# A change to a kernel

A Trainium2 kernel in Tile. Each change is traced through the code before it is run; then its result is given, and at the end why.

## The inputs

From the reference program:

~~~python
D_MODEL = 1024
BATCH = 1
SEQ = 1024
DEPTH = 1
GRID_W = 64
CTX_LEN = 256
HEAD_DIM = 64
A_HEADS = 4
A_KV_HEADS = 2
A_WIDTH = A_HEADS * HEAD_DIM
A_KV_WIDTH = A_KV_HEADS * HEAD_DIM
HY_WIDTH = 256
HY_ORDER = 2
HY_IN = (HY_ORDER + 1) * HY_WIDTH
HY_BANDS = 16
HY_EMB_DIM = 1 + 2 * HY_BANDS
HY_HIDDEN = 64
HY_FILTER_CH = 2 * HY_ORDER * HY_WIDTH
HY_FAST_DECAY = 0.3
HY_SLOW_DECAY = 1.5
HY_TARGET = 1e-2
D_HEADS = 4
D_VALUE_DIM = 2 * HEAD_DIM
D_WIDTH = D_HEADS * D_VALUE_DIM
D_QK_WIDTH = D_HEADS * 2 * HEAD_DIM
MIX_WIDTH = A_WIDTH + HY_WIDTH + D_WIDTH
IN_SPLITS = (A_WIDTH, A_WIDTH + A_KV_WIDTH, A_WIDTH + 2 * A_KV_WIDTH, A_WIDTH + 2 * A_KV_WIDTH + HY_IN, A_WIDTH + 2 * A_KV_WIDTH + HY_IN + D_QK_WIDTH, A_WIDTH + 2 * A_KV_WIDTH + HY_IN + 2 * D_QK_WIDTH)
IN_WIDTH = A_WIDTH + 2 * A_KV_WIDTH + HY_IN + 2 * D_QK_WIDTH + D_WIDTH
D_FF = 2816
ROPE_THETA = 10000.0
Q_BLOCK = 128
EPS = 1e-6
BLK = 128
NEG_INF = -1e30
SWA_WINDOW = 128
A_Q_HEADS = 4
def setup_inputs(seed=0):
    out = dict(first_inputs(seed))
    for name, value in second_inputs(seed + 1).items():
        if name != "x":
            out[name + "_2"] = value
    return out
def setup_inputs(seed=0):
    import zlib
    import numpy as np
    out = dict(_drawn_inputs(seed))
    spreads = {}
    factors = {'norm1_g': 7.293,
     'norm2_g': 5.349,
     'qn_a': 8.0,
     'kn_a': 8.0,
     'qn_d': 8.0,
     'kn_d': 8.0,
     'lam_q1': 8.0,
     'lam_k1': 8.0,
     'lam_q2': 8.0,
     'lam_k2': 8.0,
     'hy_conv_b': 3.788,
     'hy_fb3': 4.727,
     'hy_freq': 8.0,
     'g_out': 5.864,
     'ffn_conv_b': 8.0,
     'sinks_2': 64.0,
     'rel_bias_2': 7.745,
     'mla_q_norm_2': 8.0,
     'mla_kv_norm_2': 8.0,
     'b_route_group_2': 27.206,
     'b_route_expert_2': 21.636}
    for name, (base, spread) in spreads.items():
        noise = np.random.default_rng([zlib.crc32(name.encode()), seed]).standard_normal(out[name].shape)
        drawn = base * np.exp(spread * noise) if base else spread * noise
        out[name] = jnp.asarray(drawn.astype(out[name].dtype))
    for name, factor in factors.items():
        out[name] = (out[name] * factor).astype(out[name].dtype)
    return out
~~~

## The kernel

This version passes the check below. Parts that the changes do not touch are left out, as marked.

~~~python
import math
from contextlib import ExitStack
from functools import partial
import numpy as np
import concourse.bass as bass
import concourse.tile as tile
from concourse import mybir
from concourse._compat import with_exitstack
F32 = mybir.dt.float32
F32R = mybir.dt.float32r
I32 = mybir.dt.int32
AF = mybir.ActivationFunctionType
OP = mybir.AluOpType
AX = mybir.AxisListType
PSUM = bass.MemoryType.PSUM
DRAM = bass.MemoryType.DRAM
D = 1024
T = 1024
# ... lines 19 to 26 left out
class Kern:
    def __init__(self, ctx, tc, A):
# ... lines 29 to 31 left out
        self.dram = ctx.enter_context(tc.tile_pool(name="scr", bufs=1, space=DRAM))
# ... lines 33 to 60 left out
    def rows(self, p, first, last):
        o, (e, n) = ROWS[first][0], ROWS[last]
        rp = self.A["rowpack"]
        self.row = p.tile([128, e + n - o], F32, name="rows", bufs=1)
        self.nc.sync.dma_start(self.row, bass.AP(tensor=rp.tensor, offset=rp.offset + o, ap=[[0, 128], [1, e + n - o]]))
        self.row0 = o
# ... lines 67 to 74 left out
    def layer_norm(self, p, out, x, gb, parts=1, work=None, apply="svg"):
# ... lines 76 to 89 left out
        nc.scalar.activation(rs, mv[:, 1:2], AF.Sqrt, bias=self.bias(1e-5), scale=1.0 if work is None else 1.0 / D)
        nc.vector.reciprocal(rs, rs)
        if apply == "svg":
            nc.vector.tensor_scalar(nm, mv[:, 0:1], rs, -1.0, op0=OP.mult, op1=OP.mult)
            nc.scalar.activation(out, x, AF.Identity, bias=nm, scale=rs)
# ... lines 95 to 150 left out
class Rms:
# ... lines 152 to 165 left out
    def finish(self, width, eps=EPS):
# ... lines 167 to 169 left out
        k.nc.scalar.activation(r, self.ps[:, 0:self.n], AF.Sqrt, bias=k.bias(eps), scale=1.0 / width)
# ... lines 171 to 194 left out
def project_1(k):
# ... lines 196 to 202 left out
    with ExitStack() as es:
        hp = es.enter_context(tc.tile_pool(reuse_waits="tile", name="hT", bufs=1))
# ... lines 205 to 208 left out
        right = lambda e, name, bufs: e.enter_context(tc.tile_pool(reuse_waits="tile", name=name, bufs=bufs, side="right"))
        F = Filters(k, Fs)
        hyp, wp, mp = right(fs, "hyp1", 2), right(fs, "hyw", 2), right(fs, "fmat", 4)
        with tc.tile_pool(reuse_waits="tile", name="n1", bufs=1) as p, \
                tc.tile_pool(reuse_waits="tile", name="n1p", bufs=2, space=PSUM) as np_:
# ... lines 214 to 217 left out
            def moments(h):
                R.append(Rms(k, p, np_, 512, f"x{h}"))
                hs = slice(h * 512, (h + 1) * 512)
                acc = p.tile([128, 512], F32, name="xacc", bufs=1)
                for c in range(0, 8, 2):
                    xt = hp.tile([128, 2, 512], F32, name="hl", bufs=8)
                    x.tiles[h].append(xt)
                    nc.sync.dma_start(xt, A["xT"][c * 128:(c + 2) * 128, hs].rearrange("(c p) t -> p c t", p=128))
                    sq = p.tile([128, 2, 512], F32, name="xsq", bufs=2)
                    nc.scalar.activation(sq, xt, AF.Square)
# ... lines 228 to 237 left out
            for h in range(2):
                rs = R[h].spread(0, 4)
                hs = slice(h * 512, (h + 1) * 512)
                for c in range(8):
                    z = p.tile([128, 512], F32, name="xz", bufs=3)
                    if c % 2 == 0:
                        hl.tiles[h].append(hp.tile([128, 2, 512], F32R, name="hl", bufs=8))
                    modulate(k, x[:, c, hs], rs, k.a1[:, c, 0:1], k.sh1[:, c, 0:1], hh[:, c, hs], hl[:, c, hs], z,
                             "vg"[c % 2])
        def mixed(chs, g=None, ns=()):
            ns = list(ns)
            for ch in chs:
                for _ in project_hyena(k, ch, hh, hl, wp, hyp, pp):
                    for _ in range(ns.pop(0) if ns else 0):
# ... lines 252 to 278 left out
        vps = [es.enter_context(tc.tile_pool(reuse_waits="tile", name="vsp", bufs=2))]
# ... lines 280 to 282 left out
        mp = qs.enter_context(tc.tile_pool(reuse_waits="tile", name="p1m", bufs=1, space=PSUM, side="right"))
# ... lines 284 to 286 left out
        k.rows(tb, "qn_a", "kn_d")
# ... lines 288 to 298 left out
        def qk(ps, parts, t):
# ... lines 300 to 307 left out
            nc.vector.reduce_sum(st[:, :H], v3(sq), axis=AX.X)
            nc.scalar.activation(st[:, :H], st[:, :H], AF.Sqrt, bias=k.bias(EPS), scale=1.0 / 64)
# ... lines 310 to 357 left out
        def flush(lead):
            while len(waiting) > lead:
                waiting.pop(0)()
        def block(c0, n, tiles, fn, sub=lambda t: 0, w=None):
            wps.append(wps.pop(0))
            wh, wl = w or weights(wps[0], c0, n)
            for t in tiles:
# ... lines 365 to 370 left out
                if f:
                    waiting.append(f)
# ... lines 373 to 394 left out
        vps.append(es.enter_context(tc.tile_pool(reuse_waits="tile", name="vsq", bufs=4)))
# ... lines 396 to 420 left out
def project_hyena(k, ch, hh, hl, wp, p, pp):
    nc = k.nc
    wh = wp.tile([128, 8, 128], F32R, name="hywh")
    wl = wp.tile([128, 8, 128], F32R, name="hywl")
    raw = wp.tile([128, 8, 128], F32, name="hyraw", bufs=1)
# ... lines 426 to 441 left out
    nc.scalar.activation(o, u[:, 1:T + 1], AF.Identity, bias=k.cl("hy_conv_b", ch), scale=w(1))
# ... lines 443 to 458 left out
class Filters:
# ... lines 460 to 471 left out
    def network(self):
        k, p = self.k, self.p
        nc, A = k.nc, k.A
        with k.tc.tile_pool(reuse_waits="tile", name="fnet", bufs=2) as q:
# ... lines 476 to 487 left out
            for layer in range(2):
                for i in range(2):
                    x = q.tile([128, 512], F32, name="fx")
                    for e in range(2):
# ... lines 492 to 498 left out
                        nc.scalar.activation(x[es], ps[:64], AF.Identity, bias=hc[:64, layer:layer + 1],
                                             scale=hc[:64, 2:3])
# ... lines 501 to 510 left out
        nc.scalar.dma_start(self.dl, bass.AP(tensor=a.tensor, offset=a.offset, ap=[[0, 128], [1, 256]]))
    def taps(self, order):
# ... lines 513 to 518 left out
        if order == 0:
            self.ep = self.es.enter_context(k.tc.tile_pool(reuse_waits="tile", name="filE", bufs=1))
        self.E = [[self.ep.tile([128, 4, 2, 256], F32R, name=f"E{i}{x}", bufs=1) for x in "hl"] for i in range(2)]
        for n in range(4):
            sd = []
            for d in range(2):
                ps = pp.tile([128, 512], F32, name="fps")
                dc = p.tile([128, 2, 256], F32, name="dc")
                for e in range(2):
# ... lines 528 to 531 left out
                    nc.scalar.activation(dc[:, e], self.dl, AF.Exp,
                                         scale=self.tcol[:, kind * 4 + n:kind * 4 + n + 1])
# ... lines 534 to 544 left out
                sd.append(s)
            for (eh, el), op in zip(self.E, (OP.add, OP.subtract)):
# ... lines 547 to 561 left out
    def fetch(self, mps, n):
        for _ in range(n):
            kk = self.at % 8
            for i in range(2):
                m = mps[(2 * self.at + i) % len(mps)].tile([128, 2, 4, 128], F32R, name="fm")
                self.k.nc.gpsimd.dma_start(m, self.k.A["dfs"][kk, i].rearrange("p (s n c) -> p s n c", s=2, n=4))
                self.mats.append(m)
            self.at += 1
    def spectra(self, order, mps):
        k, p, pp = self.k, self.p, self.pp
        nc = k.nc
        (Ph, Pl), (Qh, Ql) = self.E
        for kk in range(8):
# ... lines 575 to 578 left out
            for i, (eh, el, e) in enumerate(((Ph, Pl, par), (Qh, Ql, 1 - par))):
                m = self.mats.pop(0)
# ... lines 581 to 585 left out
            for slot in range(3):
                t = p.tile([128, 2, 256], F32, name="dc")[:, 0]
                nc.scalar.activation(t, ps[:, 0:256], AF.Copy, scale=self.kc[:, kk, 2 * slot:2 * slot + 1])
# ... lines 589 to 605 left out
    def load(self, p, names, after=None):
# ... lines 607 to 617 left out
def _hyena(k, H, es):
# ... lines 619 to 621 left out
    mp = es.enter_context(tc.tile_pool(reuse_waits="tile", name="hdft2", bufs=1))
# ... lines 623 to 629 left out
    for order in range(2):
# ... lines 631 to 639 left out
        for c in range(2):
# ... lines 641 to 645 left out
            eo.append((te, to))
# ... lines 647 to 656 left out
        for kk in range(8):
# ... lines 658 to 678 left out
            Y.append((yh, yl))
# ... lines 680 to 682 left out
        for c in range(2):
            cs = slice(c * 128, (c + 1) * 128)
            sb = []
            for sym in range(2):
                ps = pp.tile([128, 512], F32, name="iv")
                ch = []
                for kk in range(8):
# ... lines 690 to 692 left out
                    ch.append((Y[kk][0][:, i, cs], Y[kk][1][:, i, cs], m[0][:, j], m[1][:, j]))
                k.mm3(ps, ch)
                t = p.tile([128, 512], F32, name="ivs")
                nc.scalar.activation(t, ps, AF.Copy, scale=k.rn[:, order * 2 + c:order * 2 + c + 1])
                sb.append(t)
# ... lines 698 to 703 left out
            nxt.append(o)
# ... lines 705 to 710 left out
def attention_1(k, later):
# ... lines 712 to 714 left out
    with ExitStack() as es:
# ... lines 716 to 723 left out
        k.rows(cp, "lam_q1", "lam_k2")
        def factor():
            lam = cp.tile([128, 2], F32, name="lam")
            lt = cp.tile([128, 64], F32, name="lt")
            for i in range(2):
                nc.vector.tensor_mul(lt, k.rw(f"lam_q{i + 1}"), k.rw(f"lam_k{i + 1}"))
                nc.vector.reduce_sum(lam[:, i:i + 1], lt, axis=AX.X)
# ... lines 731 to 735 left out
        def keys(i):
            kh = kp.tile([128, S_], F32R, name="kh")
            kl = kp.tile([128, S_], F32R, name="kl")
            for s, t in ((0, kh), (64, kl)):
                a = k.kT[i, s:s + 64]
                nc.gpsimd.dma_start(t, bass.AP(tensor=a.tensor, offset=a.offset, ap=[[0, 2], [S_, 64], [1, S_]]))
# ... lines 742 to 746 left out
        def soft(q, kh, kl, qb, name):
# ... lines 748 to 750 left out
            for i, (c0, n) in enumerate(((1024, 256), (0, 1024))):
# ... lines 752 to 756 left out
                nc.vector.reduce_max(m[:, i:i + 1], s, axis=AX.X, negate=True)
                S.append((c0, n, s))
# ... lines 759 to 774 left out
        def norm_row(ls, rows):
            ps = yp.tile([128, 512], F32, name="yps")
            for i, l in enumerate(ls):
                nc.vector.reciprocal(l, l)
                nc.tensor.matmul(ps[:rows, 256 + i * 128:256 + (i + 1) * 128], l.to_broadcast([128, rows]), k.ident,
                                 start=True, stop=True)
            r = p.tile([128, 256], F32, name="rl")
            nc.scalar.copy(r[:rows], ps[:rows, 256:512])
            return ps, r
        def pv_a(h, pair, v, PT, ls):
# ... lines 785 to 792 left out
            y = p.tile([128, 256], F32, name="yo")
            nc.vector.tensor_mul(y[:64], ps[:64, 256:512], r[:64])
            nc.sync.dma_start(k.yT[h * 64:(h + 1) * 64, pair * 256:(pair + 1) * 256], y[:64])
        def pv_d(h, pair, v, PT, ls):
# ... lines 797 to 803 left out
            y = p.tile([128, 256], F32, name="yo")
# ... lines 805 to 811 left out
        def score_d(qk, nlam, qb):
# ... lines 813 to 817 left out
            nc.scalar.activation(P1[:, 0:768], P1[:, 0:768], AF.Copy, scale=s)
# ... lines 819 to 821 left out
        def pairs():
            for g in range(2):
# ... lines 824 to 826 left out
                for h in (2 * g, 2 * g + 1):
                    q = queries(h)
                    for pair in range(4):
                        if h == 1 and pair == 0:
                            later(last[0])
                        yield partial(score_a, q, kh, kl), partial(pv_a, h, pair, v), pair
            nlam = factor()
            for h in range(4):
# ... lines 835 to 839 left out
                for pair in range(4):
                    yield partial(score_d, qk, nlam), partial(pv_d, h, pair, (vh, vl)), pair
        ahead(p, pairs(), turn, lambda pair: (NK, "a"), 2)
def modulation_2(k, p, pp, bank, b0, b1, load, queue):
# ... lines 844 to 856 left out
    for b in range(b0, b1):
        acc = p.tile([128, 256], F32, name="m2acc", bufs=2)
        for c in range(8):
# ... lines 860 to 870 left out
            if c == 5 and done:
                turn(*done.pop())
            if c % 2:
                yield
        done.append((b, acc))
    turn(*done.pop())
# ... lines 877 to 889 left out
def split(k, p, src, eng="g", wp=None, bufs=8):
    n = src.shape[1:]
    at = lambda t: t[:, 0:n[0]] if len(n) == 1 else t[:, 0:n[0] * n[1]].rearrange("p (c n) -> p c n", c=n[0])
    raw = at(raw_slot(p))
    wh, wl = (at((wp or p).tile([128, 1024], F32R, name="w", bufs=bufs)) for _ in range(2))
    k.nc.sync.dma_start(raw, src)
    k.hi(wh, raw)
    k.lo(wl, raw, wh, eng)
    return wh, wl
YB = 1
def merge_1(k, x1, act, ring, sp, q):
    nc, tc, A = k.nc, k.tc, k.A
    with ExitStack() as es:
# ... lines 903 to 907 left out
        W = {}
        def weights(cs, eng, wp=None):
            for c in cs:
                W[c] = split(k, ring, A["w_out"][c * 128:(c + 1) * 128], eng, wp)
# ... lines 912 to 939 left out
        for h in range(2):
# ... lines 941 to 945 left out
            for m in range(8):
# ... lines 947 to 950 left out
                k.mm3(ps, [(W[c][0][:, ms], W[c][1][:, ms], act[:, 0, c, hs], act[:, 1, c, hs]) for c in order])
# ... lines 952 to 974 left out
def ffn(k, x1, act, ring, pp):
    nc, tc, A = k.nc, k.tc, k.A
    with ExitStack() as es:
# ... lines 978 to 984 left out
        for g in range(NFF // 2):
            G, W = [], []
            for f in (2 * g, 2 * g + 1):
                wa = split(k, ring, A["w_up"][f])
# ... lines 989 to 995 left out
                nc.scalar.activation(t, a[:, 1:T + 1], AF.Identity, bias=k.cl("ffn_conv_b", f), scale=w(1))
# ... lines 997 to 999 left out
                wv = split(k, ring, A["w_up"][NFF + f])
# ... lines 1001 to 1007 left out
                G.append((gh, gl))
                W.append(split(k, ring, A["w_down"][f * 128:(f + 1) * 128], "g", p, 6))
            last = g == NFF // 2 - 1
            mh = [(m, h) for h in range(2) for m in range(8)] if last else [(m, h) for m in range(8) for h in range(2)]
            for m, h in mh:
                ms, hs = slice(m * 128, (m + 1) * 128), slice(h * 512, (h + 1) * 512)
                ps = pp.tile([128, 512], F32, name="fdn")
                k.mm3(ps, [(W[i][0][:, ms], W[i][1][:, ms], G[i][0][:, hs], G[i][1][:, hs]) for i in range(2)])
# ... lines 1016 to 1023 left out
def bias_rows(k, pp):
    nc, tc, A = k.nc, k.tc, k.A
    k.G = k.dram.tile([16, 384], F32, name="G")
    with tc.tile_pool(reuse_waits="tile", name="br", bufs=1) as p:
        rb = p.tile([32, 16], F32, name="rb")
        nc.sync.dma_start(rb, A["rel_bias"])
        for i, b in enumerate(BANDS):
# ... lines 1031 to 1034 left out
            nc.sync.dma_start(mk, bass.AP(tensor=a.tensor, offset=a.offset + i * 384, ap=[[0, 4], [1, 384]]))
# ... lines 1036 to 1042 left out
def columns(k, ring, c0, n):
    W = []
    m = 1024 // n if 1024 // n in (2, 4, 8) else 2
    for c in range(0, 8, m):
        h, l = split(k, ring, k.A["w_in_2"][c * 128:(c + m) * 128, c0:c0 + n].rearrange("(c p) n -> p c n", p=128))
        W += [(h[:, i], l[:, i]) for i in range(m)]
    return W
def band_values(k, gi, xh, xl, ring, p, pp, tp_):
# ... lines 1051 to 1054 left out
    W = columns(k, ring, vc, n)
    if n == 128:
        for h in range(2):
            ps = pp.tile([128, 512], F32, name="nps")
            hs = slice(h * 512, (h + 1) * 512)
            k.mm3(ps, [(*W[c], xh[:, c, hs], xl[:, c, hs]) for c in range(8)])
# ... lines 1061 to 1074 left out
    for b in range(8):
# ... lines 1076 to 1084 left out
        k.mm3(ps[:, :n], [(*st[c], *W[c]) for c in range(8)])
# ... lines 1086 to 1091 left out
def band_pair(k, gi, jk, xh, xl, ring, kp, pp):
# ... lines 1093 to 1095 left out
    for c0, n, dst in ((kc + jk * 128, 128, K), (qc + jk * 128 * rep, 128 * rep, Q)):
        W = columns(k, ring, c0, n)
        for j in range(n // 128):
# ... lines 1099 to 1104 left out
            for h in range(2):
# ... lines 1106 to 1113 left out
                k.mm3(o, [(W[c][0][:, js], W[c][1][:, js], *rh[c]) for c in range(8)])
# ... lines 1115 to 1127 left out
def band_units(k, gi, jk, QK, V, U, st, Y2, kp, p, sp, tp_, yp):
# ... lines 1129 to 1131 left out
    scale = 64 ** -0.5
    W = 128 if dil == 8 else 256
    c0 = 256 - W
    first = lambda b: b == 0 if dil == 1 else (b % 2 == 0 if dil == 4 else True)
    def scores(h, u, q, kh, kl, B):
# ... lines 1137 to 1140 left out
        n = 512 // W
        for i0 in range(0, 4, n):
            S = sp.tile([128, n, W], F32, name="bS")
            for i in range(i0, i0 + n):
# ... lines 1145 to 1147 left out
                if first(b):
                    o, ks = S[:, i - i0, W - 128:W], slice(b * 128, b * 128 + 128)
                nc.tensor.matmul(o, qs, kh[:, ks], start=True, stop=False)
                nc.tensor.matmul(o, qs, kl[:, ks], start=False, stop=True)
            if W == 256 and first(4 * u + i0):
                parts = ((0, 128), (1, 0))
                for i, w0 in parts:
                    nc.vector.scalar_tensor_tensor(P[:, i0 + i, w0:], S[:, i, w0:], scale, B[:, 255 - w0::-1],
                                                   op0=OP.mult, op1=OP.add)
            else:
                nc.vector.scalar_tensor_tensor(P[:, i0:i0 + n, c0:], S, scale, Br(c0, n), op0=OP.mult, op1=OP.add)
        us = slice(4 * u, 4 * u + 4)
        m, l = st[:, 0, h, us], st[:, 1, h, us]
        nc.vector.reduce_max(m, P[:, :, c0:], axis=AX.X)
# ... lines 1162 to 1172 left out
    def product(h, u, v, P):
# ... lines 1174 to 1176 left out
        if W == 128:
# ... lines 1178 to 1198 left out
        if W == 128:
            todo = [(4 * u + i, 2 * i + 1, 1, i) for i in range(4)]
        else:
            todo = []
            for i in range(-1, 4):
# ... lines 1204 to 1206 left out
                if own and nxt:
                    todo.append((b, 2 * i + 1, 2, i))
                elif own:
                    todo.append((b, 2 * i + 1, 1, i))
                elif nxt:
                    todo.append((b, 0, 1, 0))
# ... lines 1213 to 1226 left out
    for e in range(2):
# ... lines 1228 to 1231 left out
        for r in range(rep):
# ... lines 1233 to 1235 left out
            nc.sync.dma_start(B, bass.AP(tensor=g.tensor, offset=g.offset, ap=[[1, 128], [1, 256]]))
            for u in range(2):
                yield partial(scores, h, u, Q[e * rep + r], kh, kl, B), partial(product, h, u, v)
# ... lines 1239 to 1280 left out
def band_mix(k, U, F, p):
    nc = k.nc
    def rows(g, j, hs):
        f = p.tile([128, 512], F32, name="bmf")
        for e in range(2):
            a = F[g, 2 * j + e, hs]
            nc.sync.dma_start(f[64 * e:64 * e + 64], bass.AP(tensor=a.tensor, offset=a.offset, ap=[[0, 64], [1, 512]]))
        u = p.tile([128, 512], F32, name="bmu")
        nc.sync.dma_start(u, U[g][2 * j:2 * j + 2, :, hs].rearrange("h d t -> (h d) t"))
        nc.vector.tensor_mul(u, u, f)
        return u
    for h in range(2):
        hs = slice(h * 512, (h + 1) * 512)
        for j in range(2):
            nc.sync.dma_start(k.mixT[j * 128:(j + 1) * 128, hs], rows(0, j, hs))
        for j in range(2):
            acc = p.tile([128, 512], F32, name="bma")
            nc.gpsimd.tensor_add(acc, rows(1, j, hs), rows(2, j, hs))
            nc.gpsimd.tensor_add(acc, acc, rows(3, j, hs))
            nc.sync.dma_start(k.mixT[256 + j * 128:256 + (j + 1) * 128, hs], acc)
def bands(k, act, ring, ap, np_, kp, p, ps_, then):
    nc = k.nc
    xh, xl = act[:, 0], act[:, 1]
    U, ST = [], []
    sp, tp_, yp = ps_
    pp = np_[1]
    k.rows(p, "sinks_2", "sinks_2")
# ... lines 1308 to 1312 left out
    for n, (gi, jk) in enumerate(todo):
        if jk == 0:
            U.append(k.dram.tile([4, 64, T], F32, name=f"bU{gi}"))
            st = p.tile([128, 2, 4, 8], F32, name="bst")
        for scores, product in band_units(k, gi, jk, QK.pop((gi, jk)), V[gi], U[gi], st, Y2, kp, p, sp, tp_, yp):
            waiting.append((product, scores()))
# ... lines 1319 to 1321 left out
            if len(waiting) > 1:
                f, P = waiting.pop(0)
                f(P)
        if jk == BANDS[gi][3] // 2 - 1:
            ST.append(band_stats(k, gi, st))
# ... lines 1327 to 1337 left out
def mla_project(k, act, ct, kr, ring, pp):
    nc, tc, A = k.nc, k.tc, k.A
    with tc.tile_pool(reuse_waits="tile", name="mp", bufs=2) as p:
        tab = p.tile([128, 8, 2, 32], F32, name="mtab", bufs=1)
        nc.sync.dma_start(tab, A["rope2"].rearrange("(t p) (s d) -> p t s d", p=128, s=2))
        W = columns(k, ring, 2816, 416)
        for t in range(8):
            sl = slice(t * 128, (t + 1) * 128)
            ps = pp.tile([128, 512], F32, name="fup")[:, 0:416]
            k.mm3(ps, [(act[:, 0, c, sl], act[:, 1, c, sl], *W[c]) for c in range(8)])
# ... lines 1348 to 1350 left out
            for i, (a, b) in enumerate(((0, 256), (256, 384))):
                nc.scalar.activation(sq[:, :b - a], ps[:, a:b], AF.Square, accum_out=st[:, i:i + 1])
                nc.scalar.activation(st[:, i:i + 1], st[:, i:i + 1], AF.Sqrt, bias=k.bias(EPS), scale=1.0 / (b - a))
            nc.vector.reciprocal(st, st)
            for i, (a, b) in enumerate(((0, 256), (256, 384))):
                nc.scalar.activation(n[:, a:b], ps[:, a:b], AF.Copy, scale=st[:, i:i + 1])
# ... lines 1357 to 1366 left out
            for i in range(3):
# ... lines 1368 to 1370 left out
                else:
                    nc.scalar.activation(ct[:, i, sl], tp[:, i], AF.Copy, scale=g)
# ... lines 1373 to 1381 left out
class Latent:
# ... lines 1383 to 1467 left out
    def run(self, es, mix, after):
        k = self.k
        nc, tc = k.nc, k.tc
        scale = 96 ** -0.5
        pool = lambda name, bufs, **kw: es.enter_context(
            tc.tile_pool(reuse_waits="tile", name=name, bufs=bufs, side="right", **kw))
        self.sets.append(pool("ak1", 1))
        p = self.ring = pool("ma", 2)
        sp, yp = pool("mS", 2, space=PSUM), pool("mY", 1, space=PSUM)
        self.tp.append(pool("mT", 1, space=PSUM))
# ... lines 1478 to 1484 left out
        def soft(tiles, h, b):
# ... lines 1486 to 1499 left out
            nc.vector.reduce_max(m, S[:, :n], axis=AX.X)
            nc.vector.tensor_scalar(m, m, -scale, None, op0=OP.mult)
            P = p.tile([128, T], F32, name="mP", bufs=4)
            l = p.tile([128, 1], F32, name="ml", bufs=8)
            nc.scalar.activation(P[:, :n], S[:, :n], AF.Exp, bias=m, scale=scale, accum_out=l)
# ... lines 1505 to 1539 left out
        def pairs():
            nxt = self.first
            for hg in range(8 // HG):
                tiles = nxt
                more = self.heads(hg + 1) if hg + 1 < 8 // HG else None
                for h in range(HG):
                    for pair in range(3, -1, -1):
# ... lines 1547 to 1550 left out
                        if (hg, h, pair) == (8 // HG - 1, 0, 0):
                            self.tp.pop(0)
                            self.left.close()
                            after()
                        yield partial(soft, tiles, h), partial(pv, tiles, hg, h, pair), pair
        ahead(p, pairs(), turn, lambda pair: (8, "m"), 2)
def ahead(p, pairs, turn, chunks, lead):
    waiting, done = [], []
    def step():
        P, l, b, ctx, i = waiting.pop(0)
# ... lines 1561 to 1566 left out
        ctx["ls"].append(l)
        if i == 1:
            done.append(ctx)
    for score, pv, pair in pairs:
        ctx = {"ls": [], "pv": pv}
        for i in range(2):
            b = 2 * pair + i
            P, l = score(b)
            waiting.append((P, l, b, ctx, i))
            if i == 1 and done:
                d = done.pop(0)
# ... lines 1578 to 1584 left out
ALPHA = 2.0 ** 0.25
NX = 15
# ... lines 1587 to 1589 left out
class Merge2:
    def __init__(self, k, es):
        nc, A = k.nc, k.A
        self.k = k
        k.x3r = k.dram.tile([T, D], F32, name="x3r")
        pool = lambda name, **kw: es.enter_context(k.tc.tile_pool(name=name, bufs=1, reuse_waits="tile", **kw))
        wp = pool("w2")
        self.p, self.pp = pool("m2in"), pool("m2p", space=PSUM)
        self.W = []
        for c in range(8):
            raw = self.raw()
            nc.sync.dma_start(raw, A["w_out_2"][c * 128:(c + 1) * 128])
            h, l = (wp.tile([128, D], F32R, name=f"w2{x}{c}") for x in "hl")
            k.hi(h, raw)
            k.lo(l, raw, h)
            self.W.append((h, l))
    def raw(self):
        return self.p.tile([128, D], F32, name="m2raw", bufs=3)
    def run(self, rp, moe):
# ... lines 1609 to 1611 left out
        with ExitStack() as es:
            pool = lambda name, bufs, **kw: es.enter_context(
                tc.tile_pool(name=name, bufs=bufs, reuse_waits="tile", side="right", **kw))
# ... lines 1615 to 1618 left out
            nc.vector.tensor_scalar(aI, k.ident, ALPHA, None, op0=OP.mult)
            gb = p.tile([128, 2, D], F32, name="ln1b", bufs=1)
            r = A["ln1_rows"]
            nc.sync.dma_start(gb, bass.AP(tensor=r.tensor, offset=r.offset, ap=[[0, 128], [D, 2], [1, D]]))
# ... lines 1623 to 1626 left out
            nc.sync.dma_start(br, bass.AP(tensor=r.tensor, offset=r.offset, ap=[[0, 128], [1, 36]]))
            rt = Route(k, rp)
            ends = {3: 4, 6: 3, 7: 1}
            for t in range(8):
# ... lines 1631 to 1643 left out
                ch = [[(mh[:, c], ml[:, c], self.W[c][0][:, hs], self.W[c][1][:, hs]) for c in range(8)] for hs in halves]
# ... lines 1645 to 1652 left out
                nc.sync.dma_start(k.x3r[ts], z)
# ... lines 1654 to 1669 left out
class Route:
    def __init__(self, k, p):
# ... lines 1672 to 1675 left out
        k.iy, k.ix = (c.tile([128, 32 + NX], I32, name=n) for n in ("iy", "ix"))
        k.xe = c.tile([1, 16], I32, name="xe")
        k.nx = c.tile([1, 1], I32, name="nxi")
# ... lines 1679 to 1686 left out
        self.E = self.new(128, 2, 8, 4, 8)
        low = self.E[:, 0, 0:4].rearrange("p t g e -> p (t g e)")
# ... lines 1689 to 1693 left out
        self.before = f32(self.low)[0:32, 0:33]
# ... lines 1695 to 1702 left out
    def first_max(self, x, m, n):
        V = self.k.nc.vector
        mx = self.new(128, m)
        V.reduce_max(mx, x, axis=AX.X)
# ... lines 1707 to 1710 left out
        ix = self.new(128, m)
        V.tensor_reduce(ix, eq, axis=AX.X, op=OP.min)
        V.tensor_scalar(ix, ix, 100.0, None, op0=OP.add)
        V.tensor_tensor(eq, it, ix[:, :, None].to_broadcast([128, m, n]), op=OP.is_equal)
        return mx, ix, eq
    def tokens(self, t0, m):
# ... lines 1717 to 1727 left out
        V.reduce_sum(el, sel.rearrange("p t g e -> p t e g"), axis=AX.X)
# ... lines 1729 to 1732 left out
        for j, o in enumerate((o1, o2)):
            V.tensor_tensor(self.E[:, j, hs], o[:, :, None].to_broadcast([128, m, 4, 8]), ob, op=OP.mult)
        self.later = partial(self.gates, hs, m, g, gm, m1, m2)
        if t0 + m < 8:
            self.later()
    def gates(self, hs, m, g, gm, m1, m2):
# ... lines 1739 to 1744 left out
        V.reduce_sum(pg, ex, axis=AX.X)
# ... lines 1746 to 1759 left out
    def slots(self, t0, m, pp):
# ... lines 1761 to 1763 left out
        E = self.E.rearrange("p j t g e -> p j t (g e)")
        ts = slice(t0, t0 + m)
        OH = self.OH
        V.tensor_add(OH[:, ts], E[:, 0, ts], E[:, 1, ts])
# ... lines 1768 to 1779 left out
        V.tensor_tensor(tmp, E[:, :, ts], pos[:, None].to_broadcast([128, 2, m, 32]), op=OP.mult)
# ... lines 1781 to 1784 left out
        V.reduce_sum(pj, tmp, axis=AX.X)
        self.tiles(tj, pj, 0.0)
        V.scalar_tensor_tensor(pj, tj, -128.0, pj, op0=OP.mult, op1=OP.add)
        for j in range(2):
            V.scalar_tensor_tensor(self.Eo[:, j, ts], tj[:, j, :, None].to_broadcast([128, m, 32]), 0.5, E[:, j, ts],
                                   op0=OP.is_lt, op1=OP.mult)
        for t in range(t0, t0 + m):
            for j in range(2):
# ... lines 1793 to 1795 left out
                self.oh.append(oh)
# ... lines 1797 to 1799 left out
    def indices(self, at, rows):
        k, V = self.k, self.k.nc.vector
        no = self.new(128, at.stop - at.start)
        V.tensor_scalar(no, rows, 0.0, 4096.0, op0=OP.is_equal, op1=OP.mult)
        V.scalar_tensor_tensor(k.iy[:, at], no, -1.0, rows, op0=OP.add, op1=OP.add)
        V.tensor_single_scalar(k.ix[:, at], k.iy[:, at], 1, op=OP.arith_shift_right)
    def extra(self, pp):
# ... lines 1807 to 1809 left out
        E = self.E.rearrange("p j t g e -> p (j t) (g e)")
# ... lines 1811 to 1813 left out
            mm(cn[0:32, 0:1], f32(self.OH)[:, t], k.ones[:, 0:1], start=t == 0, stop=t == 7)
        nx = new(32, 1)
        self.tiles(nx, cn[0:32, 0:1], -1.0)
        xb = pp.tile([128, 64], F32, name="xb")[:, 0:33]
        mm(xb, nx.to_broadcast([32, 128]), self.before, start=True, stop=True)
        xs = new(128, 33)
        V.tensor_copy(xs, xb)
        xj = new(128, 2, 8)
        t16 = tmp.rearrange("p j t e -> p (j t) e")
        V.tensor_tensor(t16, E, xs[:, None, 0:32].to_broadcast([128, 16, 32]), op=OP.mult)
        V.reduce_sum(xj.rearrange("p j t -> p (j t)"), t16, axis=AX.X)
        V.tensor_add(xj, xj, tj)
        V.tensor_scalar(tj, tj, 0.5, 0.0, op0=OP.is_gt, op1=OP.add)
        V.tensor_mul(xj, xj, tj)
        n = NX + NX % 2
        ips = pp.tile([128, 64], F32, name="rps")[:, 0:n]
        ot = self.Eo[:, :, :, 0:n]
        V.tensor_tensor(ot.rearrange("p j t n -> p (j t) n"), iota[:, None, 1:1 + n].to_broadcast([128, 16, n]),
                        xj.rearrange("p j t -> p (j t)")[:, :, None].to_broadcast([128, 16, n]), op=OP.is_equal)
        for t in range(8):
            for j in range(2):
                mm(ips, self.oh[2 * t + j], ot[:, j, t], start=t + j == 0, stop=t + j == 8)
        self.indices(slice(32, 32 + NX), ips[:, 0:NX])
        for tab, i in zip(k.tab, (k.iy, k.ix)):
            nc.sync.dma_start(tab.rearrange("(e p) o -> p (e o)", p=128), i[:, 32:])
        self.later()
        V.tensor_copy(k.nx, xs[0:1, 32:33])
        a = t16[0:1]
        V.tensor_tensor(a, iota[0:1, 0:16, None].to_broadcast([1, 16, 32]),
                        xs[0:1, None, 1:33].to_broadcast([1, 16, 32]), op=OP.is_ge)
        xf = new(1, 16)
        V.reduce_sum(xf, a, axis=AX.X)
        V.tensor_copy(k.xe, xf)
class Weights:
    def __init__(self, k, raw, n):
        self.k, self.slots, self.i, self.q, self.first = k, [raw] * n, 0, [], True
        A = k.A
        self.src = (src for e in range(32) for src in self.chunks(A["w_gu"][e], A["w_dn"][e]))
    @staticmethod
    def chunks(gu, dn):
        return [gu[c * 128:(c + 2) * 128].rearrange("(c p) n -> p c n", p=128) for c in range(0, 8, 2)] + [
            dn[c * 128:(c + 1) * 128] for c in range(2)]
    def load(self, n, after=None):
        for _ in range(n):
            if len(self.q) == len(self.slots):
                return
            src = next(self.src, None)
            if src is None:
                return
            p = self.slots[self.i % len(self.slots)]
            self.i += 1
            self.q.append(self.fetch(p, src, self.slots.count(p), after=after))
    def fetch(self, p, src, bufs, name="eraw", after=None):
        raw = p.tile([128, 1024], F32, name=name, bufs=bufs)
        if after is not None:
            self.k.nc.gpsimd.tensor_copy(raw[:, 0:1], after)
        self.k.nc.sync.dma_start(raw if len(src.shape) == 2 else raw.rearrange("p (c n) -> p c n", c=2), src)
        return raw
    def split(self, p, other=None):
        k, W = self.k, []
        for i in range(6):
            raw = self.fetch(*other[i], 2, "eyo") if other else self.q.pop(0)
            h, l = (p.tile([128, 1024], F32R, name="ew", bufs=16) for _ in range(2))
            k.hi(h, raw)
            k.lo(l, raw, h, "g" if i in (2, 5) or self.first else "v")
            W.append((h, l))
            if not other:
                self.load(1)
        self.first = False
        return W
class Experts:
    def __init__(self, k, p, es):
        self.k, self.p = k, p
        pool = lambda name, bufs: es.enter_context(k.tc.tile_pool(reuse_waits="tile", name=name, bufs=bufs, space=PSUM))
        self.xg = [p.tile([128, D], F32, name=f"xg{i}", bufs=1) for i in range(2)]
# ... lines 1889 to 1901 stand in the diff
            ps = self.tp.tile([128, 4, 128], F32, name="etp")
            for c in range(4):
                o = (4 * g + c) * 128
                k.nc.tensor.transpose(ps[:, c], x[:, o:o + 128], k.ident)
            gs = slice(4 * g, 4 * g + 4)
# ... lines 1907 to 1913 stand in the diff
        at = lambda w, c: w[:, c % 2 * 512:c % 2 * 512 + 512]
        k.mm3(ps, [(xt[0][:, c], xt[1][:, c], *(at(w, c) for w in W[c // 2])) for c in range(8)])
        a = p.tile([128, 256], F32, name="ea")
        nc.scalar.activation(a, ps[:, 0:256], AF.Silu)
        nc.vector.tensor_mul(a, a, ps[:, 256:512])
        tp = self.hp.tile([128, 2, 128], F32, name="ehp")
        for i in range(2):
            nc.tensor.transpose(tp[:, i], a[:, i * 128:(i + 1) * 128], k.ident)
        ht = p.tile([128, 2, 2, 128], F32R, name="eht")
        k.hi(ht[:, 0], tp)
        k.lo(ht[:, 1], tp, ht[:, 0])
        yps = self.yp.tile([128, D], F32, name="eyp")
        for h in range(2):
            hs = slice(h * 512, (h + 1) * 512)
            k.mm3(yps[:, hs], [(ht[:, 0, c], ht[:, 1, c], *(w[:, hs] for w in W[4 + c])) for c in range(2)])
# ... lines 1929 to 1936 stand in the diff
                       skip_runtime_bounds_check_because="2048 rows over 32 experts of 128 leave at most 15 tiles")
    with tc.For_i(0, n, 1) as i:
        e = nc.values_load(k.xe[0:1, bass.ds(i, 1)], engines=[SP], min_val=0, max_val=31,
                           skip_runtime_bounds_check_because="a sum of at most one expert's number")
        of = lambda a: A[a][bass.ds(e, 1)].rearrange("e d n -> (e d) n")
        w = W.split(wp, [(E.p, src) for src in W.chunks(of("w_gu"), of("w_dn"))])
# ... lines 1943 to 1949 stand in the diff
        self.k, self.p = k, p
        self.gb = p.tile([128, 2, D], F32, name="lngb", bufs=1)
        a = A["ln2_rows"]
        nc.sync.dma_start(self.gb, bass.AP(tensor=a.tensor, offset=a.offset, ap=[[0, 128], [D, 2], [1, D]]))
# ... lines 1954 to 1960 stand in the diff
        y = k.y.rearrange("(t j) d -> t j d", j=2)
        rows = []
        for t in range(8):
            rows.append(q.tile([128, 2, D], F32, name="fy", bufs=8))
            nc.sync.dma_start(rows[t], y[tokens(t)])
        for t, z in enumerate(self.z):
            for j in range(2):
                nc.vector.scalar_tensor_tensor(z, rows[t][:, j], k.gate[:, t, j:j + 1], z, op0=OP.mult, op1=OP.add)
            k.layer_norm(p, z, z, self.gb, 1, rows[t][:, 0] if t < 7 else None, "svg" if t < 5 else "v")
            nc.sync.dma_start(out[tokens(t)], z)
def _vec(a, n):
    return np.ascontiguousarray(a).reshape(n, 128).T
def layout(inp):
    g = {n: np.asarray(a) for n, a in inp.items()}
    o = {}
    o["xT"] = np.ascontiguousarray(g["x"][0].T)
    o["ctxT"] = np.ascontiguousarray(g["ctx"][0].T)
    cp = np.zeros((128, sum(n for _, n in COLS.values())), np.float32)
    for name, (off, n) in COLS.items():
        a = g[name].reshape(-1)
        cp[:, off:off + n] = _vec(a, n)
    o["colpack"] = cp
    rows = []
    for name in ROWS:
        rows.append(g[name].reshape(-1))
    o["rowpack"] = np.concatenate(rows)[None]
    for name in ("w_mod", "w_in", "hy_fw1", "hy_fw2"):
        o[name] = g[name][0]
    o["w_out"] = g["w_out"][0]
    o["w_up"] = np.ascontiguousarray(g["w_up"][0].reshape(8, 128, 2 * NFF, 128).transpose(2, 1, 0, 3)).reshape(
        2 * NFF, 128, 1024)
    o["w_down"] = g["w_down"][0]
    o["w_in_2"] = g["w_in_2"][0]
    o["rel_bias"] = g["rel_bias_2"]
    uq = g["w_uq_2"][0].reshape(256, 4, 2, 96)
    r = uq[..., 64:]
    rs = np.concatenate([r[..., 16:], r[..., :16]], -1)
    o["w_uq"] = np.concatenate([a.reshape(256, 4, -1) for a in (uq[..., :64], r, rs)], 2).reshape(256, 1024)
    o["w_ukv"] = np.ascontiguousarray(g["w_ukv_2"][0].reshape(128, 4, 2, 2, 64).transpose(0, 1, 3, 2, 4)).reshape(
        128, 1024)
    o["w_out_2"] = g["w_out_2"][0]
    o["w_route"] = np.concatenate(
        [g["w_route_group_2"][0], g["w_route_expert_2"][0].transpose(1, 0, 2).reshape(D, 32)], 1)
    o["b_route"] = np.concatenate([g["b_route_group_2"].reshape(-1), g["b_route_expert_2"].reshape(-1)])[None]
    o["w_gu"] = np.concatenate([g["w_expert_gate_2"][0], g["w_expert_up_2"][0]], 2)
    o["w_dn"] = g["w_expert_down_2"][0]
    o["ln1_rows"] = np.concatenate([g["ln1_g_2"], g["ln1_b_2"]], 0)
    o["ln2_rows"] = np.concatenate([g["ln2_g_2"], g["ln2_b_2"]], 0)
    o["hy_fw3b"] = np.concatenate([g["hy_fw3"][0], g["hy_fb3"]], 0)
    o["hy_cols"] = np.stack([g["hy_fb1"][0], g["hy_fb2"][0], g["hy_freq"][0]], 1)
    o.update(tables())
    return o
def _parts(a):
    def cut(x):
        m, e = np.frexp(x)
        return np.ldexp(np.rint(m * 4096.0), e - 12)
    h = cut(a)
    return h.astype(np.float32), cut(a - h).astype(np.float32)
def _bucket(dist):
    if dist < 16:
        return dist
    a = np.log(np.float32(dist) / np.float32(16)) / np.float32(math.log(2048 / 16)) * np.float32(16)
    return min(16 + int(a), 31)
def tables():
    o = {}
    inv = np.float32(10000.0) ** (-np.arange(16, dtype=np.float32) / np.float32(16))
    tok = np.arange(T)
    rows, cols = (tok // 64).astype(np.float32), (tok % 64).astype(np.float32)
    ang = np.concatenate([rows[:, None] * inv, cols[:, None] * inv], 1).astype(np.float32)
    cos, sin = np.cos(ang), np.sin(ang)
    r = np.zeros((T, 2, 64), np.float32)
    r[:, 0, 0::2], r[:, 0, 1::2] = cos, cos
    r[:, 1, 0::2], r[:, 1, 1::2] = -sin, sin
    o["rope"] = r.reshape(T, 128)
    n = np.arange(512)
    pos = np.stack([n, 1023 - n, n + 1, 1024 - n])
# ... lines 2037 to 2048 left out
    Ce, Se = np.cos(2 * th * m * nn), np.sin(2 * th * m * nn)
    Se[:, 0] = 1.0 - 2.0 * (np.arange(512) % 2)
    Co, So = np.cos(th * (2 * m + 1) * nn), np.sin(th * (2 * m + 1) * nn)
    o["dft"] = np.stack([np.stack(_parts(a)) for a in (Ce, Se, Co, So, Ce.T, Se.T)])
    o["dfs"] = np.ascontiguousarray(o["dft"][:4].reshape(2, 2, 2, 4, 128, 4, 128).transpose(0, 5, 1, 4, 2, 3, 6)).reshape(
        8, 2, 128, 1024)
    kcol = np.zeros((8, 128, 6))
    for kk in range(8):
        f = 2 * (np.arange(128) + (kk % 4) * 128) + kk // 4
        c, s = np.cos(th * f / 2) / 1024, np.sin(th * f / 2) / 1024
        kcol[kk] = np.stack([c, s, s, -c, c, s], 1)
    kcol[0, 0] = np.array([1, 0, 0, 0, 0, 1]) / 2048
    inv2 = np.float32(10000.0) ** (-np.arange(0, 32, 2, dtype=np.float32) / np.float32(32))
    ang = (tok.astype(np.float32)[:, None] * inv2[None]).astype(np.float32)
    cos, sin = np.cos(ang), np.sin(ang)
    o["rope2"] = np.concatenate([cos, cos, -sin, sin], 1)
    o["rope2T"] = np.concatenate([np.tile(np.concatenate([c, d], 1).T, (2, 1)) for c, d in ((cos, cos), (-sin, sin))])
    o["bucket"] = np.zeros((4, 32, 384), np.float32)
    o["bandmask"] = np.full((4, 384), -1e30, np.float32)
    for i, b in enumerate(BANDS):
        for x in range(383):
            dist = x - 127
            if 0 <= dist <= b[6] and (b[5] < 8 or dist % 2 == 0):
                o["bandmask"][i, x] = 0.0
                o["bucket"][i, _bucket(dist * b[5]), x] = 1.0
    o["hy_kcol"] = np.ascontiguousarray(kcol.transpose(1, 0, 2)).astype(np.float32)
    return o
def network(k, out):
    nc, tc = k.nc, k.tc
    k.yT = k.dram.tile([D, T], F32, name="yT")
    k.mixT = k.dram.tile([D, T], F32, name="mixT")
    k.x2T = k.dram.tile([D, T], F32, name="x2T")
    project_1(k)
    with ExitStack() as hs:
        H = Hyena(k, hs)
        attention_1(k, H.prefetch)
        H.run()
    with ExitStack() as right, ExitStack() as left, ExitStack() as banks:
        pool = lambda es, name, bufs=1, **kw: es.enter_context(
            tc.tile_pool(reuse_waits="tile", name=name, bufs=bufs, **kw))
        act = pool(left, "act").tile([128, 2, 8, T], F32R, name="act")
        kr = pool(right, "krp", side="right").tile([128, T], F32R, name="krope")
        r2 = right.enter_context(ExitStack())
        ring = [(pool(r2, "ring", side="right"), 6)]
        q = pool(r2, "sq", 3, side="right")
        ring = Ring(*ring, (pool(r2, "ring2", side="right"), 2))
        sp = pool(banks, "nps", 2, space=PSUM)
        with ExitStack() as fs:
            with ExitStack() as xs:
                x1 = pool(xs, "x1p").tile([128, 8, T], F32, name="x1")
                merge_1(k, x1, act, ring, sp, q)
                pp = pool(fs, "ffp", 3, space=PSUM)
                ffn(k, x1, act, ring, pp)
            bias_rows(k, pp)
            ct = pool(r2, "cTp", side="right").tile([128, 3, T], F32, name="cT")
            mla_project(k, act, ct, kr, ring, pp)
        with ExitStack() as bs:
            kp, p = pool(bs, "bkv", 2, side="right"), pool(bs, "bn", 2, side="right")
            ps = [pool(bs, n, b, side="right", space=PSUM) for n, b in (("bS", 3), ("bT", 2), ("bY", 1))]
            mla = []
            def then():
                mla.append(Latent(k, ct, kr, ring))
                return mla[0].start()
            U, ST = bands(k, act, ring, left, (banks, sp), kp, p, ps, then)
        r2.close()
        def mix(p):
            band_mix(k, U, band_weights(k, ST, p), p)
        with ExitStack() as ms:
            later = []
            mla[0].run(r2, mix, lambda: later.append(Merge2(k, ms)))
            right.close()
            w = Weights(k, pool(right, "eraw", side="right"), 16)
            with ExitStack() as rs:
                later[0].run(pool(rs, "rt"), w)
                w.slots += [pool(right, "eraw2", side="right")] * 8
                w.load(8)
# ... lines 2125 to 2140 stand in the diff
def kernel(**inputs):
    import concourse.bacc as bacc
    from concourse.bass_utils import run_bass_kernel_spmd
    nc = bacc.Bacc("TRN2", target_bir_lowering=False, num_devices=1)
    arrays, A = {}, {}
    for name, a in layout(inputs).items():
        a = np.ascontiguousarray(a)
        arrays[f"in_{name}_dram"] = a
        A[name] = nc.dram_tensor(f"in_{name}_dram", a.shape, mybir.dt.from_np(a.dtype), kind="ExternalInput").ap()
    out = nc.dram_tensor("out_0_dram", (T, D), F32, kind="ExternalOutput").ap()
    with tile.TileContext(nc) as tc, ExitStack() as es:
        network(Kern(es, tc, A), out)
    r = run_bass_kernel_spmd(nc, [arrays], core_ids=[0])
    return np.asarray(r.results[0]["out_0_dram"]).reshape(1, T, D)
~~~

## The check

Each version is built for the chip and then run in the instruction-level simulator with its race detector on. The run must end, and the outputs must be finite and agree with the reference within bounds. A version can fail by a data race, a semaphore race, a deadlock, NaN or inf, wrong values, a read of memory that it has not written, or a refusal by the build. The simulator fills memory that was never written with NaN and refuses most reads of bytes that still belong to an earlier tile. Tile gives a tile its slot at its first write; tiles of one tag take their slots in the order in which the code first writes them, while other ready work may be reordered; a deadlock over slots is found when the kernel is built. The race detector takes semaphore waits and drains, with what follows from them, as order. Queue order serves between TensorE's matmuls and transposes, except in the row-tile case below; on another engine it does not order a compute instruction's write after an earlier compute instruction's read, whatever the distance. It also counts as data races, when nothing orders them, two engines on one PSUM bank and 32-partition quadrant, reads included; two matmuls from different row tiles of one tiling mode into one bank and quadrant; and two Pool instructions in which different Q7 cores both read or both write the same 16 partitions, the cores being counted from each operand's start partition. A wait on an engine's compute instruction covers its earlier compute instructions. Most reads of SBUF or PSUM bytes last written under another tensor's name are refused, padding included.

## Change 1, to the kernel above

~~~diff
--- before.py
+++ after.py
@@ -1889,13 +1889,16 @@
         for x in self.xg:
             k.nc.gpsimd.memset(x, 0.0)
         self.tp, self.gp, self.hp, self.yp = pool("eT", 2), pool("eG", 2), pool("eH", 1), pool("eY", 1)
-    def rows(self, ix):
-        k, p = self.k, self.p
+    def gather(self, ix):
+        k = self.k
         x = self.xg.pop(0)
         self.xg.append(x)
         k.nc.gpsimd.indirect_dma_start(out=x, out_offset=None, in_=k.x3r,
                                        in_offset=bass.IndirectOffsetOnAxis(ap=ix, axis=0), bounds_check=T - 1,
                                        oob_is_err=False)
+        return x
+    def split(self, x):
+        k, p = self.k, self.p
         xh = p.tile([128, 8, 128], F32R, name="xth", bufs=2)
         xl = p.tile([128, 8, 128], F32R, name="xtl", bufs=2)
         for g in range(2):
@@ -1907,7 +1910,7 @@
             k.hi(xh[:, gs], ps)
             k.lo(xl[:, gs], ps, xh[:, gs])
         return xh, xl
-    def ffn(self, xt, W, iy):
+    def ffn(self, xt, W):
         k, p = self.k, self.p
         nc = k.nc
         ps = self.gp.tile([128, 512], F32, name="egu")
@@ -1929,8 +1932,14 @@
         yo = p.tile([128, D], F32, name="eyo", bufs=2)
         nc.scalar.copy(yo[:, 0:512], yps[:, 0:512])
         nc.vector.tensor_copy(yo[:, 512:1024], yps[:, 512:1024])
-        nc.gpsimd.indirect_dma_start(out=k.y, out_offset=bass.IndirectOffsetOnAxis(ap=iy, axis=0), in_=yo,
-                                     in_offset=None, bounds_check=2 * T - 1, oob_is_err=False)
+        return yo
+    def scatter(self, yo, iy):
+        k = self.k
+        i = k.nc.gpsimd.indirect_dma_start(out=k.y, out_offset=bass.IndirectOffsetOnAxis(ap=iy, axis=0), in_=yo,
+                                           in_offset=None, bounds_check=2 * T - 1, oob_is_err=False)
+        k.tc.keep_in_program_order(i)
+        k.tc.declare_no_dep(i.ins, group="y", reason="no two experts' rows are the same")
+        k.tc.add_to_no_dep_group("y", i.ins)
 def extra_tiles(k, E, W, wp):
     nc, tc, A = k.nc, k.tc, k.A
     n = nc.values_load(k.nx[0:1, 0:1], min_val=0, max_val=NX,
@@ -1943,7 +1952,8 @@
         iy, ix = (E.p.tile([128, 1], I32, name=n) for n in ("eiy", "eix"))
         for at, tab in zip((iy, ix), k.tab):
             nc.sync.dma_start(at, tab[bass.ds(i * 128, 128)])
-        E.ffn(E.rows(ix), w, iy)
+        E.scatter(E.ffn(E.split(E.gather(ix)), w), iy)
+    E.xg.reverse()
 class Finish:
     def __init__(self, k, p):
         nc, A = k.nc, k.A
@@ -1954,7 +1964,7 @@
         self.z = [p.tile([128, D], F32, name="fz", bufs=8) for t in range(8)]
         for t, z in enumerate(self.z):
             nc.sync.dma_start(z, k.x3r[tokens(t)])
-            nc.scalar.activation(z, z, AF.Copy, scale=ALPHA)
+            k.tc.keep_in_program_order(nc.scalar.activation(z, z, AF.Copy, scale=ALPHA))
     def run(self, q, out):
         k, p = self.k, self.p
         nc = k.nc
@@ -2125,16 +2135,22 @@
         with ExitStack() as es:
             wp, p = pool(es, "ew"), pool(es, "ex", 2)
             E = Experts(k, p, es)
-            rows = lambda e: E.rows(k.ix[:, e:e + 1])
-            x = rows(0)
+            rows = lambda e: E.gather(k.ix[:, e:e + 1])
+            g = [rows(0), rows(1)]
             w.load(8, k.ix[:, 0:1])
+            x = E.split(g.pop(0))
             for e in range(32):
                 if e == 12:
+                    put()
                     extra_tiles(k, E, w, wp)
-                    x = rows(e)
-                nx = rows(e + 1) if e + 1 not in (12, 32) else None
-                E.ffn(x, w.split(wp), k.iy[:, e:e + 1])
-                x = nx
+                if e < 30:
+                    g.append(rows(e + 2))
+                nx = E.split(g.pop(0)) if e < 31 else None
+                y = E.ffn(x, w.split(wp))
+                if e not in (0, 12):
+                    put()
+                x, put = nx, partial(E.scatter, y, k.iy[:, e:e + 1])
+            put()
         right.close()
         F = Finish(k, pool(right, "fin", 2, side="right"))
         F.run(pool(right, "fin2", side="left"), out)
~~~

### Trace

1. The hunks in order.
- `Experts.rows` becomes `gather(ix)`, an indirect DMA from `k.x3r` into one of the two `self.xg` buffers, and `split(x)`, which transposes through `etp` and writes `xth`/`xtl` (bufs=2).
- `ffn` loses `iy` and returns `yo` (tag `eyo`, bufs=2). The new `scatter` issues the indirect write to `k.y`, pins its program order and puts it in no-dependency group "y".
- `extra_tiles` calls the four parts in sequence, then does `E.xg.reverse()`.
- `Finish` pins the ACT scaling of the `fz` tiles in program order.
- The expert loop gathers two experts ahead, splits one ahead and scatters one late, through `put`. Expert 12's split is now made before the dynamic loop, and expert 13's gather is also in flight there.

2. Does the two-buffer rotation hand out a buffer whose data is still wanted? `g = [rows(0), rows(1)]` puts expert 0 in xg0 and expert 1 in xg1, and the list returns to [xg0, xg1]. `x = E.split(g.pop(0))` reads xg0. At e=0, `rows(2)` writes xg0 after the traced transposes of expert 0, then the split pops expert 1 from xg1. At e=1, `rows(3)` writes xg1 after that split's reads. In general, gather e+2 uses buffer e%2, whose reader, split e, was traced one trip earlier. The write after read is on one named tile, so the dependency is tracked.

3. The middle trip is e=11: `rows(13)` is gather number 14 and goes to xg1. Split 12 pops xg0, leaving g=[expert 13 in xg1] and the list [xg0, xg1]. At e=12, `gather(ix)` in `extra_tiles` is traced once, pops xg0 and leaves [xg1, xg0]. Every runtime trip therefore uses xg0, whose old content was already split, and xg1 keeps expert 13. Would the next gather then hit xg1? `E.xg.reverse()` restores [xg0, xg1], so `rows(14)` writes xg0 and the split pops expert 13 from xg1. The parity is right.

4. Last trips: at e=29, `rows(31)` is issued and expert 30 is split. At e=30, `e < 30` is false and split 31 pops the last entry. At e=31, `nx` is None and g is empty. There is no index 32 into `k.ix` and no pop from an empty list.

5. Which scatter does each `put` stand for? At e=0 the call is skipped and `put` becomes scatter 0, so the name exists by its first use at e=1. At e=11, `put()` sends 10 and is rebound to 11. At e=12 the top `put()` sends 11, then the exclusion `(0, 12)` prevents a second send and `put` becomes 12. At e=13 it sends 12. The final `put()` sends 31. Each expert is scattered once. `partial` binds `y` and the `k.iy` slice at creation, so no late binding changes them.

6. Can the late scatter starve a slot? `eyo` has two slots. In ffn(e), tile e needs the slot of e-2, and scatter e-2 was traced during trip e-1. For yo2, scatter 0 was traced at e=1. Inside the dynamic loop `self.fetch(*other[i], 2, "eyo")` takes six raw tiles on the same tag and then `yo` takes one. A pending yo11 would leave one slot and a scatter that sits behind the loop; `put()` before `extra_tiles` sends it first. Both slots can become free, and the loop's own scatter follows its ffn.

7. `xth`/`xtl` across the loop: expert 12 holds one slot of each. Split 11's is released by ffn 11, traced before. The loop's split uses that second slot and releases it at its ffn. Split 13 then takes it while expert 12 is live. Two suffice. `ew` has 16 slots: each split needs 12, released by the matmuls of the previous ffn in program order, so pinned order does not close a cycle. The scatter's Pool position, after the `k.lo` splits of trip e, needs only data traced earlier.

8. Rows not gathered: with `bounds_check=T - 1`, an empty position has index 4095, shifted to 2047, and leaves the buffer as it was. Both buffers were cleared by `k.nc.gpsimd.memset(x, 0.0)`, and later content is finite x3r rows. The matching output index 4095 exceeds 2*T-1 = 2047, so nothing is written. NaN does not enter here.

9. Is the claim in `declare_no_dep` true? A row of `k.y` is a token and choice. `indices` gives a filled slot its own row minus one; the fixed tiles and the extra tiles hold different ranks within an expert. Real destinations do not repeat, within one DMA or between two. The Trainium skill's DMA page says two DMAs are unordered on one queue, which is harmless for disjoint bytes. The declared group removes edges only between its members, the scatters; `yo` and `iy` are produced by instructions outside the group, so their read-after-write edges have no reason to go.

10. The sharper question is the reader: `dma_start(rows[t], y[tokens(t)])` must be ordered after all scatters, not just 31. The Trainium skill's DMA page gives a kernel author ordering by the completion count. Slot reuse orders some: yo31 overwrites yo29's slot, so scatter 29 is complete before 31 starts. Scatter 30 has no such link. It is covered if the dependency history keeps both group members as writers of `k.y`; `add_to_no_dep_group("y", i.ins)` names only scatters, so the reads in `Finish.run`, being outside the group, should keep an edge to each member. The builder's code for this is not printed, and this remains the residual risk.

11. Around the loop: gather 13 and the last scatters may be in flight at its entry. Nothing in the body touches xg1, and the loop's `k.y` rows are disjoint from those of scatter 11. `k.ix` and `k.iy` columns are only read. No second Pool compute instruction with cross-core partitions is introduced.

12. Legality: the DMAs remain on GpSimd, and their operands are the same SBUF and DRAM tensors as before. `Finish` scales `z` on ACT after its load into the same tile; pinning order there adds no access, and its inputs come from `k.x3r`, independent of the scatters. No tag gains a buffer, so space is unchanged.

13. Weighing: rotation, slots, the count of scatters and the loop crossing all close on printed lines. The riskiest access is the final read of `k.y` against scatter 30. It closes if group membership, stated only for scatters, leaves outside readers ordered behind every member. If it does not, a data race may be met first. The forecast is a pass, with that race as the main alternative.

Verdict before the run: it passes the check (chance of passing: 73 in 100).

### Result

The version passed the check.

## Why change 1 passed

A near version produced NaN or inf:

~~~text
NonfiniteError: ymoe_22481 has 16384 nan elements, 6.25%
~~~

From that version to this one (the hunks that bear on the fault; 2 others are left out):

~~~diff
--- before.py
+++ after.py
@@ -1890,11 +1890,14 @@
             k.nc.gpsimd.memset(x, 0.0)
         self.tp, self.gp, self.hp, self.yp = pool("eT", 2), pool("eG", 2), pool("eH", 1), pool("eY", 1)
-    def rows(self, ix):
-        k, p = self.k, self.p
+    def gather(self, ix):
+        k = self.k
         x = self.xg.pop(0)
         self.xg.append(x)
-        k.nc.gpsimd.indirect_dma_start(out=x[0:64], out_offset=None, in_=k.x3r,
-                                       in_offset=bass.IndirectOffsetOnAxis(ap=ix[0:64], axis=0), bounds_check=T - 1,
+        k.nc.gpsimd.indirect_dma_start(out=x, out_offset=None, in_=k.x3r,
+                                       in_offset=bass.IndirectOffsetOnAxis(ap=ix, axis=0), bounds_check=T - 1,
                                        oob_is_err=False)
+        return x
+    def split(self, x):
+        k, p = self.k, self.p
         xh = p.tile([128, 8, 128], F32R, name="xth", bufs=2)
         xl = p.tile([128, 8, 128], F32R, name="xtl", bufs=2)
@@ -1930,6 +1933,12 @@
         nc.scalar.copy(yo[:, 0:512], yps[:, 0:512])
         nc.vector.tensor_copy(yo[:, 512:1024], yps[:, 512:1024])
-        nc.gpsimd.indirect_dma_start(out=k.y, out_offset=bass.IndirectOffsetOnAxis(ap=iy[0:64], axis=0), in_=yo[0:64],
-                                     in_offset=None, bounds_check=2 * T - 1, oob_is_err=False)
+        return yo
+    def scatter(self, yo, iy):
+        k = self.k
+        i = k.nc.gpsimd.indirect_dma_start(out=k.y, out_offset=bass.IndirectOffsetOnAxis(ap=iy, axis=0), in_=yo,
+                                           in_offset=None, bounds_check=2 * T - 1, oob_is_err=False)
+        k.tc.keep_in_program_order(i)
+        k.tc.declare_no_dep(i.ins, group="y", reason="no two experts' rows are the same")
+        k.tc.add_to_no_dep_group("y", i.ins)
 def extra_tiles(k, E, W, wp):
     nc, tc, A = k.nc, k.tc, k.A
@@ -1944,5 +1953,6 @@
         for at, tab in zip((iy, ix), k.tab):
             nc.sync.dma_start(at, tab[bass.ds(i * 128, 128)])
-        E.ffn(E.rows(ix), w, iy)
+        E.scatter(E.ffn(E.split(E.gather(ix)), w), iy)
+    E.xg.reverse()
 class Finish:
     def __init__(self, k, p):
@@ -2126,14 +2136,20 @@
             wp, p = pool(es, "ew"), pool(es, "ex", 2)
             E = Experts(k, p, es)
-            rows = lambda e: E.rows(k.ix[:, e:e + 1])
-            x = rows(0)
+            rows = lambda e: E.gather(k.ix[:, e:e + 1])
+            g = [rows(0), rows(1)]
             w.load(8, k.ix[:, 0:1])
+            x = E.split(g.pop(0))
             for e in range(32):
                 if e == 12:
+                    put()
                     extra_tiles(k, E, w, wp)
-                    x = rows(e)
-                nx = rows(e + 1) if e + 1 not in (12, 32) else None
-                E.ffn(x, w.split(wp), k.iy[:, e:e + 1])
-                x = nx
+                if e < 30:
+                    g.append(rows(e + 2))
+                nx = E.split(g.pop(0)) if e < 31 else None
+                y = E.ffn(x, w.split(wp))
+                if e not in (0, 12):
+                    put()
+                x, put = nx, partial(E.scatter, y, k.iy[:, e:e + 1])
+            put()
         right.close()
         F = Finish(k, pool(right, "fin", 2, side="right"))
~~~

The change splits `rows` into `gather` and `split`, takes `scatter` out of `ffn`, and moves the fixed tiles' scatters late. The easiest break is coverage: `Finish.run` loads every row of `y[tokens(t)]`, so each filled slot must be written to `k.y` exactly once, at full height. `put` sends 0 at e=1, 10 at e=11, 11 ahead of `extra_tiles`, 12 at e=13, 30 at e=31 and 31 at the end. Each call uses whole `yo` and whole `iy`.

The near version cut this to `iy[0:64]` and `yo[0:64]`, in the fixed tiles and in the dynamic loop. Filled slots in positions 64 to 127 were never scattered. The message fits one load of 128 tokens by two choices: 256 rows of 1024 are 262144 elements, and 16384 of them are 16 rows, 6.25%. The simulator's NaN fill gives the value. That this is the `fy` load is likely, since the message names only `ymoe_22481`. The halved gather alone would leave the zeros of the `memset` in rows 64 to 127, which are finite.

The buffer rotation holds as well. After 14 gathers the list is [xg0, xg1], the loop body uses xg0, and `E.xg.reverse()` sends expert 14 back to xg0 while xg1 keeps expert 13.

The trace in hindsight. The forecast was right. Step 5 decided coverage by expert, and steps 3 and 6 decided the crossing of the dynamic loop.

The trace counted scatters but never asked whether each covers all 128 positions, which is where the near version fails; step 12 only noted that the operands are the same tensors. Step 9 took disjoint destinations partly from ranking lines that are left out. Step 10 left open whether readers outside group "y" wait for scatter 30. The pass shows that no race was detected there; how the builder keeps that edge is still not printed. The schedule was not run on a chip here.

To carry over. When an indirect scatter into DRAM is split off and delayed, count that every tile is sent once and also that each call spans every filled row the later full read needs; a skipped row stays unwritten.
